# A change to a kernel

A Trainium2 kernel in Tile. Each change is traced through the code before it is run; then its result is given, and at the end why.

## The inputs

From the reference program:

~~~python
D_MODEL = 1024
BATCH = 1
SEQ = 256
DEPTH = 2
EPS = 1e-6
NEG_BIG = -1e30
CONV_A_WIDTH = D_MODEL
CONV_A_K = 3
ATTN_HEADS = 16
HEAD_DIM = 64
ATTN_WIDTH = ATTN_HEADS * HEAD_DIM
ROT_DIM = HEAD_DIM // 4
ROPE_THETA = 500000.0
DILATED_PATTERNS = ((128, 1), (512, 4), (2048, 16))
Q_BLOCK = 128
SSD_EXPAND = 2
SSD_WIDTH = SSD_EXPAND * D_MODEL
SSD_HEAD_DIM = 64
SSD_HEADS = SSD_WIDTH // SSD_HEAD_DIM
SSD_GROUPS = 4
SSD_STATE = 128
SSD_CONV_K = 5
SSD_CHUNK = 128
SSD_CONV_DIM = SSD_WIDTH + 2 * SSD_GROUPS * SSD_STATE
N_BRANCH = 3
D_FF = 4 * D_MODEL
IN_SIZES = (3 * CONV_A_WIDTH, 3 * ATTN_WIDTH, SSD_WIDTH, SSD_CONV_DIM, 2 * SSD_HEADS, N_BRANCH * D_MODEL)
D_IN_PROJ = 3 * CONV_A_WIDTH + 3 * ATTN_WIDTH + SSD_WIDTH + SSD_CONV_DIM + 2 * SSD_HEADS + N_BRANCH * D_MODEL
kernel_name = "hybrid_conv_dilattn_ssd_encoder"
_drawn_inputs = setup_inputs
def setup_inputs(seed: int = 0) -> dict:
    key = jax.random.key(seed)
    ks = jax.random.split(key, 20)
    f32 = jnp.float32
    nrm = lambda k, shape, scale: jax.random.normal(k, shape, f32) * scale
    x = jax.random.normal(ks[0], (BATCH, SEQ, D_MODEL), f32)
    offsets = jax.random.randint(ks[1], (BATCH, 1), 0, 1024, dtype=jnp.int32)
    positions = offsets + jnp.arange(SEQ, dtype=jnp.int32)[None, :]
    dt_init = jnp.exp(jax.random.uniform(ks[9], (DEPTH, 2, SSD_HEADS), f32, math.log(1e-3), math.log(1e-1)))
    return {
        "x": x,
        "positions": positions,
        "mix_norm_w": 1.0 + nrm(ks[2], (DEPTH, D_MODEL), 0.02),
        "w_in": nrm(ks[3], (DEPTH, D_MODEL, D_IN_PROJ), D_MODEL ** -0.5),
        "conv_a_w": nrm(ks[4], (DEPTH, CONV_A_K, CONV_A_WIDTH), CONV_A_K ** -0.5),
        "w_a_out": nrm(ks[5], (DEPTH, CONV_A_WIDTH, D_MODEL), CONV_A_WIDTH ** -0.5),
        "w_b_out": nrm(ks[6], (DEPTH, ATTN_WIDTH, D_MODEL), ATTN_WIDTH ** -0.5),
        "ssd_conv_w": nrm(ks[7], (DEPTH, SSD_CONV_K, SSD_CONV_DIM), SSD_CONV_K ** -0.5),
        "ssd_conv_b": nrm(ks[8], (DEPTH, SSD_CONV_DIM), 0.02),
        "ssd_a_log": jnp.log(jax.random.uniform(ks[10], (DEPTH, 2, SSD_HEADS), f32, 1.0, 16.0)),
        "ssd_dt_bias": dt_init + jnp.log(-jnp.expm1(-dt_init)),
        "ssd_d": 1.0 + nrm(ks[11], (DEPTH, SSD_HEADS), 0.02),
        "ssd_norm_w": 1.0 + nrm(ks[12], (DEPTH, SSD_WIDTH), 0.02),
        "w_c_out": nrm(ks[13], (DEPTH, SSD_WIDTH, D_MODEL), SSD_WIDTH ** -0.5),
        "w_o": nrm(ks[14], (DEPTH, D_MODEL, D_MODEL), D_MODEL ** -0.5),
        "mlp_norm_w": 1.0 + nrm(ks[15], (DEPTH, D_MODEL), 0.02),
        "w_ff1": nrm(ks[16], (DEPTH, D_MODEL, D_FF), D_MODEL ** -0.5),
        "w_ff2": nrm(ks[17], (DEPTH, D_FF, D_MODEL), D_FF ** -0.5),
        "final_norm_w": 1.0 + nrm(ks[18], (D_MODEL,), 0.02),
    }
def setup_inputs(seed=0):
    import zlib
    import numpy as np
    out = dict(_drawn_inputs(seed))
    spreads = {}
    factors = {'ssd_conv_b': 3.032, 'ssd_d': 8.0, 'ssd_norm_w': 4.662, 'final_norm_w': 2.91}
    for name, (base, spread) in spreads.items():
        noise = np.random.default_rng([zlib.crc32(name.encode()), seed]).standard_normal(out[name].shape)
        drawn = base * np.exp(spread * noise) if base else spread * noise
        out[name] = __import__('jax').numpy.asarray(drawn.astype(out[name].dtype))
    for name, factor in factors.items():
        out[name] = (out[name] * factor).astype(out[name].dtype)
    return out
~~~

## The kernel

This version passes the check below.

~~~python
import heapq
import math
from contextlib import ExitStack
import numpy as np
import concourse.bass as bass
import concourse.tile as tile
from concourse import mybir
from concourse._compat import with_exitstack
F32 = mybir.dt.float32
F32R = mybir.dt.float32r
I32 = mybir.dt.int32
AF = mybir.ActivationFunctionType
ALU = mybir.AluOpType
PSUM = bass.MemoryType.PSUM
P = 128
D = 1024
S = 256
DEPTH = 2
KT = 8
HEADS = 16
FF = 4 * D
EPS = 1e-6
C_MIXW, C_MLPW, C_CONVA, C_SCW, C_SCB, C_SNW, C_SD, C_DTB, C_ALOG, C_SGN = (
    0, 8, 16, 40, 160, 184, 200, 216, 217, 218)
NSMALL = 219
K_ID, K_CNT, K_TRI, K_MSK, K_INVF, K_ROT, K_ROTC, K_RSGN = (
    0, 128, 640, 1152, 1408, 1409, 1410, 1411)
NCONST = 1412
SWAP = [j + 8 if j < 8 else j - 8 if j < 16 else j for j in range(32)]
TWO_PI = 2.0 * math.pi
PRIO_W = 300
T2 = 4
ATT_DELAY = 5
SSD_EVERY = 3
CUM_BUFS = 4
Y_DELAY = 5
SSD_RESUME = 5
SSD_START = 4
GN_DELAY = 9, 9
GN_DELAY2 = 6, 5
def _bits(v, n):
    m, e = math.frexp(v)
    return math.ldexp(round(m * 2.0**n), e - n)
PI_1 = _bits(TWO_PI, 11)
PI_2 = _bits(TWO_PI - PI_1, 11)
PI_3 = TWO_PI - PI_1 - PI_2
class Slots:
    def __init__(self):
        self.now, self.seq, self.heap = 0, 0, []
    def launch(self, job, delay=0):
        heapq.heappush(self.heap, (self.now + delay, self.seq, job))
        self.seq += 1
    def tick(self):
        self.now += 1
        while self.heap and self.heap[0][0] <= self.now:
            _, seq, job = heapq.heappop(self.heap)
            d = next(job, None)
            if d is not None:
                heapq.heappush(self.heap, (self.now + max(d, 1), seq, job))
    def until(self, done):
        while not done():
            assert self.heap
            self.tick()
@with_exitstack
def trunk_kernel(ctx: ExitStack, tc: tile.TileContext, xT, pos, wst, wdt, small, fin, consts, out):
    nc = tc.nc
    PE, ACT, DVE, POOL = nc.tensor, nc.scalar, nc.vector, nc.gpsimd
    cpool = ctx.enter_context(tc.tile_pool(name="cpool", bufs=1))
    b8 = ctx.enter_context(tc.tile_pool(name="b8", bufs=11))
    wraw = ctx.enter_context(tc.tile_pool(name="wraw", bufs=4))
    wspl = ctx.enter_context(tc.tile_pool(name="wspl", bufs=3))
    tmp = ctx.enter_context(tc.tile_pool(name="tmp", bufs=1))
    dram = ctx.enter_context(tc.tile_pool(name="dram", bufs=1, space=bass.MemoryType.DRAM))
    psp = ctx.enter_context(tc.tile_pool(name="psp", bufs=1, space=PSUM))
    ctx.enter_context(tc.manual_schedule(engines={mybir.EngineType.PE}))
    x = cpool.tile([P, KT, S], F32, name="x")
    cst = cpool.tile([P, NCONST], F32, name="cst")
    cosT = cpool.tile([P, S], F32, name="cosT")
    posi = cosT.bitcast(I32)
    sm = [cpool.tile([P, NSMALL], F32, name=f"sm{l}") for l in range(DEPTH)]
    FIRST = 10**6
    def at(rank):
        return tc.high_priority(offset=FIRST - 10000 * rank)
    with at(0):
        nc.scalar.dma_start(sm[0][:, 0:C_MLPW], small[0][:, 0:C_MLPW])
    for k in range(0, 8, 2):
        with at(k):
            nc.sync.dma_start(x[:, k : k + 2, :], xT[:, k : k + 2, :])
    with at(8):
        nc.sync.dma_start(cst[:, K_ID:K_CNT], consts[:, K_ID:K_CNT])
    ident = cst[:, K_ID : K_ID + 128]
    cntm = cst[:, K_CNT : K_CNT + 512].rearrange("p (q k) -> p q k", q=2)
    tri = cst[:, K_TRI : K_TRI + 512].rearrange("p (j l) -> p j l", j=4)
    ones = cpool.tile([P, 2], F32, name="ones")
    POOL.memset(ones, 1.0)
    epsc = cpool.tile([P, 1], F32, name="epsc")
    POOL.memset(epsc, EPS)
    def held(gate, *loads):
        for dst, src in loads:
            POOL.tensor_copy(dst[:, 0:1], gate)
            nc.gpsimd.dma_start(dst, src)
    held(x[:, 7, 0:1], (sm[0][:, C_MLPW:NSMALL], small[0][:, C_MLPW:NSMALL]),
         (cst[:, K_MSK:NCONST], consts[:, K_MSK:NCONST]))
    msk = cst[:, K_MSK : K_MSK + 256].rearrange("p (d l) -> p d l", d=2)
    sinT = cpool.tile([P, S], F32, name="sinT")
    def bank(tag, bufs):
        return psp.tile([P, 512], F32, name=tag, tag=tag, bufs=bufs)
    def mmbank():
        return bank("mm", 4)
    def big(name, dt=F32R):
        return b8.tile([P, 8, 256], dt, name=name, tag="b8")
    def t2k(name):
        return tmp.tile([P, 2, 256], F32, name=name, tag="t2", bufs=T2)
    def halves(ps):
        return ps.rearrange("p (h s) -> p h s", h=2)
    slots = Slots()
    tick = slots.tick
    class Stream:
        def __init__(self, l):
            self.l, self.i = l, 0
        def load(self, src):
            rank = {(0, 1): 1, (0, 2): 3, (0, 3): 5}.get((self.l, self.i))
            n = 512 if rank else 1024
            raw = wraw.tile([P, 1024], F32, name="raw")
            for i in range(0, 1024, n):
                with at(rank + i // 512) if rank else tc.high_priority(offset=PRIO_W):
                    q = nc.scalar if rank == 1 and i == 0 else nc.sync
                    q.dma_start(raw[:, i : i + n], src[:, i : i + n])
            with at(rank) if rank else tc.high_priority(offset=PRIO_W):
                wh = wspl.tile([P, 1024], F32R, name="wh")
                wl = wspl.tile([P, 1024], F32R, name="wl")
                for i in range(0, 1024, n):
                    split_to(wh[:, i : i + n], wl[:, i : i + n], raw[:, i : i + n])
            return wh, wl
        def next(self):
            p, h = divmod(self.i, 2)
            self.i += 1
            return self.load(wst[self.l, p][:, h * 1024 : h * 1024 + 1024])
    def split_to(dst_h, dst_l, src):
        ACT.copy(dst_h, src)
        DVE.tensor_tensor(dst_l, src, dst_h.bitcast(F32), ALU.subtract)
    def product(ps, w, r, kts=range(8), first=True, last=True):
        wh, wl = (t.rearrange("p (k c) -> p k c", k=8) for t in w)
        rh, rl = r
        for kt in kts:
            PE.matmul(ps, wh[:, kt, :], rh[:, kt, :], start=first and kt == kts[0], stop=False,
                      skip_group_check=True)
            PE.matmul(ps, wh[:, kt, :], rl[:, kt, :], start=False, stop=False, skip_group_check=True)
            PE.matmul(ps, wl[:, kt, :], rh[:, kt, :], start=False, stop=last and kt == kts[-1],
                      skip_group_check=True)
            if kt % 4 == 3:
                tick()
    def chunks(st, n, r, kbs=None):
        ps = mmbank()
        for h in range(n):
            if kbs is None:
                product(ps[:, h * 256 : h * 256 + 256], st.next(), r)
            else:
                for kb in range(kbs):
                    product(ps[:, h * 256 : h * 256 + 256], st.next(), r[kb], range(8), kb == 0, kb == kbs - 1)
        return halves(ps)[:, 0:n, :]
    class Pairs:
        def __init__(self, name, n):
            self.t = [big(f"{name}{i}").rearrange("p (k q) s -> p k q s", q=2) for i in range(n)]
        def both(self, kt):
            return self.t[kt // 4][:, kt % 4].rearrange("p q s -> p (q s)")
        def part(self, kt, q, n=1):
            return self.t[kt // 4][:, kt % 4 : kt % 4 + n, q, :]
        def parts(self):
            return [(t[:, :, 0, :], t[:, :, 1, :]) for t in self.t]
    def crossed(st, r, kbs=1):
        ps = mmbank()
        for kb in range(kbs):
            wh, wl = (t.rearrange("p (k c) -> p k c", k=8) for t in st.next())
            for k in range(8):
                kt = 8 * kb + k
                PE.matmul(ps, wh[:, k, :], r.both(kt), start=kt == 0, stop=False, skip_group_check=True)
                PE.matmul(ps[:, 0:256], wl[:, k, :], r.part(kt, 0)[:, 0, :], start=False,
                          stop=kt == 8 * kbs - 1, skip_group_check=True)
                if k % 4 == 3:
                    tick()
        return ps
    def wide(st, r, sink, lag=0):
        rows = sum(h.shape[1] for h, _ in r)
        per = r[0][0].shape[1]
        for c in range(2):
            ps = [mmbank(), mmbank()]
            n = rows // 2
            ws = {}
            order = [(i, t) for i in range(n) for t in range(2)]
            for i, t in sorted(order, key=lambda a: (a[0] + lag * a[1], a[1])):
                if t == 0:
                    ws[i] = [t_.rearrange("p (k c) -> p k c", k=2) for t_ in st.next()]
                wh, wl = ws[i] if t == 0 else ws.pop(i)
                us = slice(t * 128, t * 128 + 128)
                for k in range(2):
                    kt = 2 * i + k
                    rh, rl = (t_[:, kt % per, us] for t_ in r[kt // per])
                    PE.matmul(ps[t], rh, wh[:, k, :], start=kt == 0, stop=False)
                    PE.matmul(ps[t], rh, wl[:, k, :], start=False, stop=False)
                    PE.matmul(ps[t], rl, wh[:, k, :], start=False, stop=kt == rows - 1)
                if i == n - 1:
                    sink(t, c, ps[t])
                tick()
    def half(tile_, t, c):
        v_ = tile_.rearrange("p a b -> p (a b)").rearrange("p (t c) -> p t c", t=2)
        return v_[:, t, c * 512 : c * 512 + 512]
    GROUPS = [(0, 2), (2, 2), (4, 2), (6, 1), (7, 1)]
    class Squares:
        def __init__(self):
            self.acc = tmp.tile([P, 2, 256], F32, name="sqa", bufs=2)
            self.n = 0
        def add(self, c):
            n = c.shape[1]
            if self.n == 0:
                assert n == 2
                ACT.activation(self.acc, c, AF.Square)
            else:
                sq = t2k("sq")
                ACT.activation(sq[:, 0:n, :], c, AF.Square)
                a = self.acc[:, 0:n, :]
                DVE.tensor_tensor(a, a, sq[:, 0:n, :], ALU.add)
            self.n += n
        def mean(self, n, sqrt):
            a = self.acc[:, 0, :]
            DVE.tensor_tensor(a, a, self.acc[:, 1, :], ALU.add)
            ps = bank("pt", 1)
            for t in range(2):
                PE.matmul(ps[:, t : t + 1], a[:, t * 128 : t * 128 + 128], ones[:, 0:1],
                          start=True, stop=True)
            ms = tmp.tile([P, 2], F32, name="ms", bufs=2)
            rs = tmp.tile([P, 2], F32, name="rs", bufs=2)
            if sqrt:
                ACT.activation(ms, ps[:, 0:2], AF.Sqrt, bias=epsc, scale=1.0 / n)
            else:
                DVE.tensor_scalar(ms, ps[:, 0:2], 1.0 / n, EPS, ALU.mult, ALU.add)
            DVE.reciprocal(rs, ms)
            return rs
    def bcast_tokens(rs):
        ps = bank("pt", 1)
        for t in range(2):
            PE.matmul(ps[:, t * 128 : t * 128 + 128], rs[:, t : t + 1].to_broadcast([P, P]), ident,
                      start=True, stop=True)
        return ps[:, 0:256]
    def scaled_split(dst, kt, wcol):
        h, lo = (dst.part(kt, q)[:, 0, :] for q in range(2)) if isinstance(dst, Pairs) else (
            t[:, kt, :] for t in dst)
        ACT.activation(h, x[:, kt, :], AF.Copy, scale=wcol)
        DVE.scalar_tensor_tensor(lo, x[:, kt, :], wcol, h.bitcast(F32), ALU.mult, ALU.subtract)
    def rotary_tables():
        pf = tmp.tile([P, S], F32, name="pf", tag="rt0")
        DVE.tensor_copy(pf, posi)
        ang = tmp.tile([P, S], F32, name="ang", tag="rt1")
        DVE.tensor_scalar(ang, pf, cst[:, K_INVF : K_INVF + 1], None, ALU.mult)
        MAG = 1.5 * 2.0**23
        k = tmp.tile([P, S], F32, name="rk", tag="rt2")
        DVE.tensor_scalar(k, ang, 1.0 / TWO_PI, MAG, ALU.mult, ALU.add)
        DVE.tensor_scalar(k, k, MAG, None, ALU.subtract)
        kh = tmp.tile([P, S], F32, name="rkh", tag="rt3")
        MAG2 = MAG * 4096.0
        DVE.tensor_scalar(kh, k, MAG2, None, ALU.add)
        DVE.tensor_scalar(kh, kh, MAG2, None, ALU.subtract)
        kl = tmp.tile([P, S], F32, name="rkl", tag="rt0")
        DVE.tensor_tensor(kl, k, kh, ALU.subtract)
        for kk, c in ((kh, PI_1), (kl, PI_1), (kh, PI_2), (kl, PI_2), (k, PI_3)):
            DVE.scalar_tensor_tensor(ang, kk, -c, ang, ALU.mult, ALU.add)
        lim = 3.1415925
        DVE.tensor_scalar(ang, ang, lim, -lim, ALU.min, ALU.max)
        sn = tmp.tile([P, S], F32, name="sn", tag="rt2")
        ACT.activation(sn, ang, AF.Sin)
        DVE.tensor_scalar(sinT, sn, cst[:, K_RSGN : K_RSGN + 1], None, ALU.mult)
        DVE.scalar_tensor_tensor(ang, ang, -1.0, ang, ALU.mult, ALU.max)
        DVE.tensor_scalar(ang, ang, -1.0, math.pi / 2, ALU.mult, ALU.add)
        cs = tmp.tile([P, S], F32, name="cs", tag="rt3")
        ACT.activation(cs, ang, AF.Sin)
        DVE.tensor_scalar(cosT, cs, cst[:, K_ROT : K_ROT + 1], cst[:, K_ROTC : K_ROTC + 1], ALU.mult, ALU.add)
    def final(st, r, r2):
        xt = big("xtok", F32).rearrange("p a b -> p (a b)").rearrange("p (t c) -> p t c", t=2)
        fw = big("finw", F32)[:, 0:4, :].rearrange("p a b -> p (a b)")
        nc.gpsimd.dma_start(fw, fin.to_broadcast([P, D]))
        ssq = tmp.tile([P, 2, 2], F32, name="ssq")
        ms = tmp.tile([P, 2], F32, name="msf")
        rs = tmp.tile([P, 2], F32, name="rsf")
        def turn_x():
            for t in range(2):
                for q in range(2):
                    tp = bank("s", 2)
                    for k in range(4):
                        PE.transpose(tp[:, k * 128 : k * 128 + 128],
                                     x[:, 4 * q + k, t * 128 : t * 128 + 128], ident)
                    ACT.copy(xt[:, t, q * 512 : q * 512 + 512], tp)
                    yield 1
        def sink(t, c, ps):
            h = slice(c * 512, c * 512 + 512)
            xv = xt[:, t, h]
            with tc.high_priority(offset=PRIO_W):
                DVE.scalar_tensor_tensor(xv, ps, r2[:, t : t + 1], xv, ALU.mult, ALU.add)
                sq = t2k("sq").rearrange("p a b -> p (a b)")
                ACT.activation(sq, xv, AF.Square, accum_out=ssq[:, t, c : c + 1])
                DVE.tensor_tensor(xv, xv, fw[:, h], ALU.mult)
            if c == 0:
                if t == 0:
                    load_sqrt(ssq[:, 0, 0:1])
                return
            s1 = ssq[:, t, 0:1]
            DVE.tensor_tensor(s1, s1, ssq[:, t, 1:2], ALU.add)
            ACT.activation(ms[:, t : t + 1], s1, AF.Sqrt, bias=epsc, scale=1.0 / D)
            DVE.reciprocal(rs[:, t : t + 1], ms[:, t : t + 1])
            ACT.activation(xt[:, t, 0:512], xt[:, t, 0:512], AF.Copy, scale=rs[:, t : t + 1])
            nc.scalar.dma_start(out[:, t, 0:512], xt[:, t, 0:512])
            DVE.tensor_scalar(xt[:, t, 512:1024], xt[:, t, 512:1024], rs[:, t : t + 1], None, ALU.mult)
            nc.sync.dma_start(out[:, t, 512:1024], xt[:, t, 512:1024])
        slots.launch(turn_x(), 2)
        wide(st, r, sink, 1)
        return None, None
    def layer(l, xw, squares):
        prm = sm[l]
        def col(c):
            return prm[:, c : c + 1]
        st = Stream(l)
        done = set()
        oy_free = [0]
        uh, ul = u = big("uh"), big("ul")
        norm = {}
        def norm_job():
            norm["rs"] = rs = squares.mean(D, True)
            yield 3
            pn = bcast_tokens(rs)
            for kt in range(KT):
                uf = tmp.tile([P, S], F32, name="uf", tag="cacc", bufs=4)
                DVE.scalar_tensor_tensor(uf, x[:, kt, :], col(C_MIXW + kt), pn, ALU.mult, ALU.mult)
                split_to(uh[:, kt, :], ul[:, kt, :], uf)
            if l == 0:
                held(uh[:, 7, 0:1].bitcast(F32), (posi, pos.to_broadcast([P, S])),
                     (cst[:, K_CNT:K_MSK], consts[:, K_CNT:K_MSK]), (sm[1], small[1]))
            done.add("u")
        slots.launch(norm_job(), 7)
        v = big("v", F32)
        vv = v.rearrange("p a b -> p (a b)").rearrange("p (t c) -> p t c", t=2)
        def v_sink(t, c, ps):
            slots.until(lambda: "rs" in norm)
            ACT.activation(half(v, t, c), ps, AF.Copy, scale=norm["rs"][:, t : t + 1])
        wide(st, [xw], v_sink)
        assert "u" in done
        ssd = {}
        def dt_job(ps):
            r_ = tmp.tile([P, S], F32, name="dt_r", tag="rt0")
            DVE.tensor_scalar(r_, ps, col(C_DTB), None, ALU.add)
            ab = tmp.tile([P, S], F32, name="dt_ab", tag="rt1")
            DVE.scalar_tensor_tensor(ab, r_, -1.0, r_, ALU.mult, ALU.max)
            ex = tmp.tile([P, S], F32, name="dt_ex", tag="rt2")
            ACT.activation(ex, ab, AF.Exp, scale=-1.0)
            zero = tmp.tile([P, 1], F32, name="zero")
            dtcol = tmp.tile([P, 1], F32, name="dtcol")
            DVE.tensor_scalar(zero, ab[:, 0:1], 0.0, None, ALU.min)
            ACT.activation(dtcol, col(C_ALOG), AF.Exp, bias=zero)
            DVE.tensor_tensor(dtcol, dtcol, col(C_SGN), ALU.mult)
            DVE.tensor_scalar(ab, ex, 2.0, None, ALU.add)
            rc = tmp.tile([P, S], F32, name="dt_rc", tag="rt3")
            DVE.reciprocal(rc, ab)
            DVE.tensor_tensor(ex, ex, rc, ALU.mult)
            w_ = tmp.tile([P, S], F32, name="dt_w", tag="rt1")
            DVE.tensor_tensor(w_, ex, ex, ALU.mult)
            pl = tmp.tile([P, S], F32, name="dt_p", tag="rt3")
            DVE.tensor_scalar(pl, w_, 1.0 / 15.0, None, ALU.mult)
            for c in (13.0, 11.0, 9.0, 7.0, 5.0, 3.0):
                DVE.scalar_tensor_tensor(pl, pl, 1.0 / c, w_, ALU.add, ALU.mult)
            DVE.scalar_tensor_tensor(pl, pl, 1.0, ex, ALU.add, ALU.mult)
            DVE.tensor_scalar(r_, r_, 0.0, None, ALU.max)
            DVE.scalar_tensor_tensor(pl, pl, 2.0, r_, ALU.mult, ALU.add)
            DVE.tensor_scalar(pl, pl, dtcol, None, ALU.mult)
            yield 16
            tp = bank("pt", 1)
            for t in range(2):
                PE.transpose(tp[:, t * 128 : t * 128 + 128], pl[:, t * 128 : t * 128 + 128], ident)
            tpv = tp[:, 0:256].rearrange("p (t c) -> p t c", t=2)
            dtt = tmp.tile([P, 2, 128], F32, name="dtt", tag="rt2")
            DVE.tensor_scalar(dtt[:, :, 0:64], tpv[:, :, 0:64], 1.18e-38, None, ALU.max)
            DVE.tensor_copy(dtt[:, :, 64:128], tpv[:, :, 64:128])
            lnd = tmp.tile([P, 2, 64], F32, name="lnd")
            ACT.activation(lnd, dtt[:, :, 0:64], AF.Ln)
            yield 6
            pc = bank("pt", 1)
            pcv = pc[:, 0:128].rearrange("p (t c) -> p t c", t=2)
            for t in range(2):
                for d in range(2):
                    PE.matmul(pcv[:, t, d * 32 : d * 32 + 32], tri[:, 2 * d + t, :],
                              dtt[:, t, 64 + d * 32 : 96 + d * 32], start=True, stop=True)
            bs = tmp.tile([P, 2, 64], F32, name="bs")
            DVE.tensor_tensor(bs, lnd, pcv, ALU.subtract)
            cum = tmp.tile([P, 2, 64], F32, name="cum", tag="rt1")
            DVE.tensor_copy(cum, pcv)
            yield 10
            tp = bank("pt", 1)
            for t in range(2):
                PE.transpose(tp[0:64, t * 128 : t * 128 + 128], cum[:, t, :], ident)
            cumT = tmp.tile([64, S], F32, name="cumT", tag="rt3")
            ACT.copy(cumT, tp[0:64, 0:256])
            cumd = dram.tile([32, 2, S], F32, name="cumd", bufs=2)
            for d in range(2):
                nc.sync.dma_start(cumd[:, 1 - d, :], cumT[32 * d : 32 * d + 32, :])
            ssd["bs"], ssd["cum"] = bs, cumd
            if l == 0:
                yield 4
                rotary_tables()
        ps = mmbank()[:, 0:256]
        product(ps, st.load(wdt[l]), u)
        slots.launch(dt_job(ps))
        xs = [big(f"xs{i}", F32) for i in range(2)]
        def xsr(ct):
            return xs[ct // 8][:, ct % 8, :]
        def conv5(raw, ps, wct):
            acc = tmp.tile([P, S], F32, name="cacc", bufs=4)
            wc = C_SCW + 5 * wct
            ACT.activation(acc, ps, AF.Identity, bias=col(C_SCB + wct), scale=col(wc + 2))
            for j in (0, 1, 3, 4):
                lo, hi = max(0, 2 - j), min(S, S + 2 - j)
                DVE.scalar_tensor_tensor(acc[:, lo:hi], raw[:, lo + j - 2 : hi + j - 2], col(wc + j),
                                         acc[:, lo:hi], ALU.mult, ALU.add)
            ACT.activation(raw, acc, AF.Silu)
        def decays(h):
            cr = tmp.tile([P, 4, P], F32, name="cr", bufs=CUM_BUFS)
            nc.scalar.dma_start(cr.rearrange("p (d t) l -> p d (t l)", d=2),
                              ssd["cum"][h : h + 1].to_broadcast([P, 2, S]))
            return cr
        def heads(ct):
            return [decays(2 * ct + j) for j in range(2)] if ct < 16 else None
        ahead, pend = [], []
        def ssd_pair(g, hp, xt, cb, ar, crs):
            bs = ssd["bs"]
            ct = 4 * g + hp
            while ct >= 3 and ("y", ct - 3) not in done:
                yield 1
            av = []
            for j in range(2):
                h = 2 * ct + j
                cr = crs[j]
                a = ar[(2 * ct + j) % len(ar)]
                av.append(a)
                lg = tmp.tile([P, 2, P], F32, name="lg", tag="cacc", bufs=4)
                POOL.tensor_tensor(lg, cr[:, 0::3, :], msk, ALU.add)
                DVE.tensor_tensor(cr[:, 1:3, :], cr[:, 1:3, :], msk, ALU.add)
                for t in range(2):
                    ACT.activation(lg[:, t, :], lg[:, t, :], AF.Exp,
                                   bias=bs[:, t, 32 * (1 - t) + h : 32 * (1 - t) + h + 1])
                for t in range(2):
                    ACT.activation(a[:, t * 256 : t * 256 + 256],
                                   cr[:, 2 - 2 * t : 4 - 2 * t, :].rearrange("p t l -> p (t l)"), AF.Exp,
                                   bias=bs[:, t, 32 * t + h : 32 * t + h + 1])
                ad = a.rearrange("p (q l) -> p q l", q=4)[:, 0::3, :]
                DVE.tensor_tensor(ad, ad, lg, ALU.add)
                DVE.tensor_tensor(a, a, cb, ALU.mult)
            ahead.append(heads(ct + 2))
            pend.append((hp, xt, av))
            if hp % 2:
                yield Y_DELAY
                while slots.now < oy_free[0]:
                    yield 1
                oy_free[0] = slots.now + 2
                y_products(g)
        def y_products(g):
            py = bank("oy", 1)
            two = [pend.pop(0) for _ in range(2)]
            for q, (hp, xt, av) in enumerate(two):
                for t in range(2):
                    for j in range(2):
                        PE.matmul(py[j * 64 : j * 64 + 64, q * 256 : q * 256 + 256],
                                  xt[:, t, hp * 128 + j * 64 : hp * 128 + j * 64 + 64],
                                  av[j][:, t * 256 : t * 256 + 256], start=t == 0, stop=t == 1)
            for q, (hp, xt, av) in enumerate(two):
                ct = 4 * g + hp
                xv = xsr(ct)
                DVE.scalar_tensor_tensor(xv, xv, col(C_SD + ct), py[:, q * 256 : q * 256 + 256],
                                         ALU.mult, ALU.add)
                done.add(("y", ct))
        def ssd_job():
            ar4 = big("ar", F32).rearrange("p (b c) s -> p b (c s)", b=4)
            ar2 = tmp.tile([P, 2, 512], F32, name="ar2")
            ar = [ar4[:, i, :] for i in range(4)] + [ar2[:, i, :] for i in range(2)]
            ahead.extend(heads(ct) for ct in range(2))
            for g in range(4):
                bc = bcs[g]
                xt = tmp.tile([P, 2, 512], F32, name="xt", bufs=2)
                cb = tmp.tile([P, 512], F32, name="cb", bufs=2)
                for t in range(2):
                    tx = bank("pt", 1)
                    for j in range(4):
                        PE.transpose(tx[:, j * 128 : j * 128 + 128],
                                     xsr(4 * g + j)[:, t * 128 : 128 + t * 128], ident)
                    with tc.high_priority(offset=PRIO_W):
                        ACT.copy(xt[:, t, :], tx)
                    if t == 0:
                        pb = bank("s", 2)
                        for i in range(2):
                            PE.matmul(pb[:, i * 256 : i * 256 + 256], bc[:, 0, i * 128 : i * 128 + 128],
                                      bc[:, 1, :], start=True, stop=True)
                        with tc.high_priority(offset=PRIO_W):
                            ACT.copy(cb, pb)
                        yield 1
                for hp in range(4):
                    while "qk" in done and ("att", SSD_RESUME) not in done:
                        yield 1
                    slots.launch(ssd_pair(g, hp, xt, cb, ar, ahead.pop(0)), 1)
                    yield SSD_EVERY
        bcs = []
        ah, al = big("ah"), big("al")
        for g in range(4):
            bc = tmp.tile([P, 2, 256], F32, name="bc", bufs=4)
            bcs.append(bc)
            y = chunks(st, 2, u)
            ACT.copy(bc, y)
            conv5(bc[:, 0, :], y[:, 0, :], 16 + g)
            conv5(bc[:, 1, :], y[:, 1, :], 20 + g)
            av = []
            for q in range(2):
                t_ = t2k("ca")
                ACT.copy(t_, chunks(st, 2, u))
                av.append(t_)
                c0 = 4 * g + 2 * q
                y = chunks(st, 2, u)
                ACT.copy(xs[c0 // 8][:, c0 % 8 : c0 % 8 + 2, :], y)
                for h in range(2):
                    conv5(xsr(c0 + h), y[:, h, :], c0 + h)
            bgt, ca = av
            cx = t2k("cx")
            DVE.tensor_tensor(cx, chunks(st, 2, u), ca, ALU.mult)
            for h in range(2):
                wc = C_CONVA + 3 * (2 * g + h)
                DVE.tensor_scalar(ca[:, h, :], cx[:, h, :], col(wc + 1), None, ALU.mult)
                DVE.scalar_tensor_tensor(ca[:, h, 1:S], cx[:, h, 0 : S - 1], col(wc), ca[:, h, 1:S],
                                         ALU.mult, ALU.add)
                DVE.scalar_tensor_tensor(ca[:, h, 0 : S - 1], cx[:, h, 1:S], col(wc + 2), ca[:, h, 0 : S - 1],
                                         ALU.mult, ALU.add)
            DVE.tensor_tensor(ca, ca, bgt, ALU.mult)
            split_to(ah[:, 2 * g : 2 * g + 2, :], al[:, 2 * g : 2 * g + 2, :], ca)
        slots.launch(ssd_job(), SSD_START)
        mix = big("mix", F32)
        def gate(dst):
            wide(st, [u], lambda t, c, ps: ACT.activation(half(dst, t, c), ps, AF.Tanh, scale=0.5))
        ga = big("ga", F32)
        gate(ga)
        wide(st, [(ah, al)], lambda t, c, ps: DVE.scalar_tensor_tensor(
            half(mix, t, c), half(ga, t, c), 1.0, ps, ALU.add, ALU.mult))
        bh, bl = big("bh"), big("bl")
        scr = big("scr", F32).rearrange("p (b c) s -> p b c s", b=4)
        values = []
        def attention(c, qk):
            scs, prts = [], []
            sps = [bank("s", 2), bank("s", 2)]
            for t in range(2):
                for j in range(2):
                    rows = slice(j * 64, j * 64 + 64)
                    PE.matmul(sps[j][:, t * 256 : t * 256 + 256], qk[rows, 0, t * 128 : t * 128 + 128],
                              qk[rows, 1, :], start=True, stop=True)
            for j, sp in enumerate(sps):
                sc = scr[:, (2 * c + j) % 4]
                scs.append(sc)
                mx = tmp.tile([P, 2], F32, name="mx", bufs=4)
                den = tmp.tile([P, 2], F32, name="den", bufs=4)
                rden = tmp.tile([P, 2], F32, name="rden", bufs=4)
                for t in range(2):
                    DVE.tensor_tensor_reduce(sc[:, t, :], sp[:, t * 256 : t * 256 + 256], cntm[:, t, :],
                                             1.0, -3.0e38, ALU.add, ALU.max, mx[:, t : t + 1])
                DVE.tensor_scalar(mx, mx, -0.125, None, ALU.mult)
                for t in range(2):
                    ACT.activation(sc[:, t, :], sc[:, t, :], AF.Exp, bias=mx[:, t : t + 1], scale=0.125,
                                   accum_out=den[:, t : t + 1])
                DVE.reciprocal(rden, den)
                for t in range(2):
                    ACT.activation(sc[:, t, :], sc[:, t, :], AF.Copy, scale=rden[:, t : t + 1])
            yield 2
            yield 3
            for j in range(2):
                tp = bank("pt", 1)
                for kb in range(2):
                    for t in range(2):
                        PE.transpose(tp[:, kb * 256 + t * 128 : kb * 256 + t * 128 + 128],
                                     scs[j][:, t, kb * 128 : kb * 128 + 128], ident)
                prt = tmp.tile([P, 512], F32, name="prt", tag="prt" if c % 2 else "sqa", bufs=2)
                prts.append(prt)
                with tc.high_priority(offset=PRIO_W):
                    ACT.copy(prt, tp)
                yield 2 + j
            values.append(prts)
            if c % 2 == 0:
                return
            while slots.now < oy_free[0]:
                yield 1
            oy_free[0] = slots.now + 2
            po = bank("oy", 1)
            for q in range(2):
                prts = values.pop(0)
                for kb in range(2):
                    for j in range(2):
                        hd = 2 * (c - 1 + q) + j
                        PE.matmul(po[j * 64 : j * 64 + 64, q * 256 : q * 256 + 256],
                                  vv[:, kb, hd * 64 : hd * 64 + 64],
                                  prts[j][:, kb * 256 : kb * 256 + 256], start=kb == 0, stop=kb == 1)
            two = slice(c - 1, c + 1)
            with tc.high_priority(offset=PRIO_W):
                ACT.copy(bh[:, two, :], halves(po))
                DVE.tensor_tensor(bl[:, two, :], halves(po), bh[:, two, :].bitcast(F32), ALU.subtract)
            done.add(("att", c - 1))
            done.add(("att", c))
            if c == 7:
                done.add("attention")
        done.add("qk")
        cosb = cosT.unsqueeze(1).to_broadcast([P, 2, 256])
        sinb = sinT.unsqueeze(1).to_broadcast([P, 2, 256])
        for c in range(8):
            psv = chunks(st, 2, u)
            qk = tmp.tile([P, 2, 256], F32, name="qk", bufs=2)
            sw = t2k("sw")
            DVE.tensor_tensor(qk, psv, cosb, ALU.mult)
            DVE.stream_shuffle(sw, psv, SWAP)
            DVE.tensor_tensor(sw, sw, sinb, ALU.mult)
            DVE.tensor_tensor(qk, qk, sw, ALU.add)
            slots.launch(attention(c, qk), ATT_DELAY)
        def gated_add(g_):
            def sink(t, c, ps):
                th, m = half(g_, t, c), half(mix, t, c)
                DVE.scalar_tensor_tensor(th, th, 1.0, ps, ALU.add, ALU.mult)
                DVE.tensor_tensor(m, m, th, ALU.add)
            return sink
        gb = big("gb", F32)
        gate(gb)
        slots.until(lambda: "attention" in done)
        wide(st, [(bh, bl)], gated_add(gb))
        ch = [big(f"ch{i}") for i in range(2)]
        cl = [big(f"cl{i}") for i in range(2)]
        def group_norm(g, xg, sq):
            last = g == 3
            with tc.high_priority(offset=2 * PRIO_W if last else 0):
                rs = sq.mean(512, True)
            yield GN_DELAY2[last]
            with tc.high_priority(offset=2 * PRIO_W if last else 0):
                pn = bcast_tokens(rs)
                for j in range(4):
                    ct = 4 * g + j
                    xv = xg[:, j, :]
                    DVE.scalar_tensor_tensor(xv, xv, col(C_SNW + ct), pn, ALU.mult, ALU.mult)
                    split_to(ch[ct // 8][:, ct % 8, :], cl[ct // 8][:, ct % 8, :], xv)
            done.add(("norm", g))
        for g in range(4):
            xg = xs[g // 2][:, (4 * g) % 8 : (4 * g) % 8 + 4, :]
            sq = Squares()
            for q in range(2):
                sz = t2k("sz")
                ACT.activation(sz, chunks(st, 2, u), AF.Silu)
                slots.until(lambda: ("y", 4 * g + 2 * q + 1) in done and ("y", 4 * g + 2 * q) in done)
                xq = xg[:, 2 * q : 2 * q + 2, :]
                DVE.tensor_tensor(xq, xq, sz, ALU.mult)
                sq.add(xq)
            slots.launch(group_norm(g, xg, sq), GN_DELAY[g == 3])
        gc = big("gc", F32)
        gate(gc)
        slots.until(lambda: ("norm", 3) in done)
        mh, ml = big("mh"), big("ml")
        mixv = mix.rearrange("p a b -> p (a b)").rearrange("p (t c) -> p t c", t=2)
        def turn(kt, n):
            tp = bank("s", 2)
            for k in range(n):
                for t in range(2):
                    PE.transpose(tp[:, k * 256 + t * 128 : k * 256 + t * 128 + 128],
                                 mixv[:, t, (kt + k) * 128 : (kt + k) * 128 + 128], ident)
            tv = halves(tp)[:, 0:n, :]
            with tc.high_priority(offset=2 * PRIO_W):
                ACT.mul(mh[:, kt : kt + n, :], tv, 0.5)
                DVE.scalar_tensor_tensor(ml[:, kt : kt + n, :], tv, 0.5, mh[:, kt : kt + n, :].bitcast(F32),
                                         ALU.mult, ALU.subtract)
        def turn_job(c):
            for k in range(2):
                turn(4 * c + 2 * k, 2)
                yield 1
            done.add(("mix", c))
        add_c = gated_add(gc)
        def c_sink(t, c, ps):
            with tc.high_priority(offset=2 * PRIO_W if c else 0):
                add_c(t, c, ps)
            if t == 1 and c == 0:
                slots.launch(turn_job(0), 6)
        wide(st, [(ch[0], cl[0]), (ch[1], cl[1])], c_sink, 1)
        xm = Pairs("xm", 2)
        sq = Squares()
        m = mh, ml
        head = [st.next() for _ in range(3)]
        ps = [mmbank(), mmbank()]
        outs = [ps[i // 2][:, (i % 2) * 256 : (i % 2) * 256 + 256] for i in range(4)]
        for i in range(2):
            product(outs[i], head[i], m, range(0, 4), i == 0, False)
        turn(4, 2)
        turn(6, 2)
        product(outs[2], head[2], m, range(0, 4), True, False)
        for i in range(2):
            product(outs[i], head[i], m, range(4, 8), False, True)
        for c0, n in GROUPS:
            if c0 == 0:
                y = halves(ps[0])
            elif c0 == 2:
                product(outs[2], head[2], m, range(4, 8), False, True)
                product(outs[3], st.next(), m)
                y = halves(ps[1])
            else:
                y = chunks(st, n, m)
            xv = x[:, c0 : c0 + n, :]
            DVE.tensor_tensor(xv, xv, y, ALU.add)
            for kt in range(c0, c0 + n):
                scaled_split(xm, kt, col(C_MLPW + kt))
            sq.add(xv)
        last = l + 1 == DEPTH
        r2 = {}
        def mlp_norm():
            rs = sq.mean(D, False)
            if last:
                r2["t"] = rs
            else:
                yield 3
                r2["c"] = tmp.tile([P, S], F32, name="r2", tag="rt0")
                ACT.copy(r2["c"], bcast_tokens(rs))
        slots.launch(mlp_norm(), 4)
        sr = Pairs("sr", 8)
        for c2 in range(16):
            r1 = t2k("r1")
            for h in range(2):
                ps = crossed(st, xm)
                ACT.copy(r1[:, h, :], ps[:, 256:512])
                DVE.tensor_tensor(r1[:, h, :], r1[:, h, :], ps[:, 0:256], ALU.add)
            hs, ls = (sr.part(2 * c2, q, 2) for q in range(2))
            DVE.scalar_tensor_tensor(r1, r1, 0.0, r1, ALU.max, ALU.mult)
            ACT.copy(hs, r1)
            DVE.tensor_tensor(ls, r1, hs.bitcast(F32), ALU.subtract)
        assert r2
        if last:
            return final(st, sr.parts(), r2["t"])
        nxt = big("xwh"), big("xwl")
        squares = Squares()
        for c0, n in GROUPS:
            t2 = t2k("t2")[:, 0:n, :]
            for h in range(n):
                ps = crossed(st, sr, 4)
                ACT.copy(t2[:, h, :], ps[:, 256:512])
                DVE.tensor_tensor(t2[:, h, :], t2[:, h, :], ps[:, 0:256], ALU.add)
            DVE.tensor_tensor(t2, t2, r2["c"].unsqueeze(1).to_broadcast([P, n, 256]), ALU.mult)
            xv = x[:, c0 : c0 + n, :]
            DVE.tensor_tensor(xv, xv, t2, ALU.add)
            for kt in range(c0, c0 + n):
                scaled_split(nxt, kt, sm[l + 1][:, C_MIXW + kt : C_MIXW + kt + 1])
            squares.add(xv)
            if c0 == 4:
                load_sqrt(squares.acc[:, 0, 0:1])
        return nxt, squares
    warm = cpool.tile([P, 1], F32, name="warm")
    def load_sqrt(a):
        ACT.activation(warm, a, AF.Sqrt)
    load_sqrt(epsc)
    zeros = tmp.tile([P, S], F32, name="zeros", tag="rt0")
    DVE.memset(zeros, 0.0)
    idle = bank("s", 2)
    for i in range(5):
        PE.matmul(idle[:, 0:256], zeros[:, 0:128], zeros, start=True, stop=True)
    xw = big("xwh"), big("xwl")
    squares = Squares()
    for kt in range(KT):
        with at(kt):
            scaled_split(xw, kt, sm[0][:, C_MIXW + kt : C_MIXW + kt + 1])
    for c2 in range(4):
        squares.add(x[:, 2 * c2 : 2 * c2 + 2, :])
    for l in range(DEPTH):
        xw, squares = layer(l, xw, squares)
def _blocks(w):
    k, n = w.shape
    return w.reshape(k // 1024, 8, P, n // P, P).transpose(3, 0, 2, 1, 4)
def _wide(w):
    k = w.shape[0]
    return list(w.reshape(k // 256, 2, P, 2, 512).transpose(3, 0, 2, 1, 4).reshape(k // 128, P, 1024))
def _weight_stream(w_in, w_a, w_b, w_c, w_o, w1, w2, last):
    seq = []
    oa, oq, oz, ox, og = 0, 3072, 6144, 8192, 11328
    inb = {o: _blocks(w_in[:, o : o + n])[:, 0] for o, n in
           ((oa, 3072), (oq, 2048), (oz, 2048), (ox, 3072))}
    xb, ab = inb[ox], inb[oa]
    seq += _wide(w_in[:, oq + 2048 : oq + 3072])
    for g in range(4):
        seq += [xb[16 + g], xb[20 + g], ab[2 * g], ab[2 * g + 1]]
        seq += [xb[4 * g], xb[4 * g + 1], ab[8 + 2 * g], ab[9 + 2 * g]]
        seq += [xb[4 * g + 2], xb[4 * g + 3], ab[16 + 2 * g], ab[17 + 2 * g]]
    seq += _wide(w_in[:, og : og + 1024]) + _wide(w_a)
    for c in range(8):
        seq += [inb[oq][c], inb[oq][8 + c]]
    seq += _wide(w_in[:, og + 1024 : og + 2048]) + _wide(w_b)
    seq += list(inb[oz]) + _wide(w_in[:, og + 2048 : og + 3072]) + _wide(w_c)
    for w in (w_o, w1) + (() if last else (w2,)):
        wb = _blocks(w)
        for c in range(wb.shape[0]):
            seq += list(wb[c])
    if last:
        seq += _wide(w2)
    n = len(seq)
    out = np.empty((n // 2, P, 2, 1024), np.float32)
    for i, b in enumerate(seq):
        out[i // 2, :, i % 2, :] = b.reshape(P, 1024)
    return out.reshape(n // 2, P, 2048)
def _constants():
    c = np.zeros((P, NCONST), np.float32)
    i = np.arange(P)
    c[:, K_ID : K_ID + 128] = np.eye(P)
    q = np.arange(S)[:, None]
    k = np.arange(S)[None, :]
    cnt = (np.abs(q - k) <= 64).astype(np.int64) + (q % 4 == k % 4) + (q % 16 == k % 16)
    lg = np.where(cnt > 0, 8.0 * np.log(np.maximum(cnt, 1)), -1e30).astype(np.float32)
    c[:, K_CNT : K_CNT + 512] = lg.reshape(2, P, S).transpose(1, 0, 2).reshape(P, 512)
    t, l = i[:, None], i[None, :]
    for j, m in enumerate((-(t > l).astype(np.float32), t <= l, t >= l, -(t < l).astype(np.float32))):
        c[:, K_TRI + 128 * j : K_TRI + 128 * j + 128] = m
    c[:, K_MSK : K_MSK + 128] = np.where(l <= t, 0.0, -1e30)
    c[:, K_MSK + 128 : K_MSK + 256] = np.where(l >= t, 0.0, -1e30)
    inv = np.array([1.0, 0.1939227432012558, 0.03760603070259094, 0.007292664609849453, 0.0014142135623842478,
                    0.00027424818836152554, 5.3182957344688475e-05, 1.0313385246263351e-05], np.float32)
    d = i % 64
    rot = d < 16
    c[:, K_INVF] = np.where(rot, inv[d % 8], 0.0)
    c[:, K_ROT] = rot
    c[:, K_ROTC] = ~rot
    c[:, K_RSGN] = np.where(d < 8, -1.0, np.where(rot, 1.0, 0.0))
    return c
def _cm(v):
    return np.moveaxis(v.reshape(v.shape[:-1] + (-1, P)), -1, 0)
def kernel(**inputs):
    import concourse.bacc as bacc
    from concourse.bass_utils import run_bass_kernel_spmd
    a = {k: np.asarray(v) for k, v in inputs.items()}
    wst = np.stack([
        _weight_stream(a["w_in"][l], a["w_a_out"][l], a["w_b_out"][l], a["w_c_out"][l], a["w_o"][l],
                       a["w_ff1"][l], a["w_ff2"][l], l + 1 == DEPTH) for l in range(DEPTH)])
    dtw = a["w_in"][:, :, 11264:11328]
    dtw = np.concatenate([dtw, dtw], axis=2)
    wdt = np.stack([_blocks(dtw[l])[0, 0].reshape(P, 1024) for l in range(DEPTH)])
    small = np.zeros((DEPTH, P, NSMALL), np.float32)
    for l in range(DEPTH):
        s = small[l]
        s[:, C_MIXW : C_MIXW + 8] = _cm(a["mix_norm_w"][l])
        s[:, C_MLPW : C_MLPW + 8] = _cm(a["mlp_norm_w"][l])
        s[:, C_CONVA : C_CONVA + 24] = _cm(a["conv_a_w"][l]).transpose(0, 2, 1).reshape(P, 24)
        s[:, C_SCW : C_SCW + 120] = _cm(a["ssd_conv_w"][l]).transpose(0, 2, 1).reshape(P, 120)
        s[:, C_SCB : C_SCB + 24] = _cm(a["ssd_conv_b"][l])
        s[:, C_SNW : C_SNW + 16] = _cm(a["ssd_norm_w"][l])
        s[:, C_SD : C_SD + 16] = _cm(np.repeat(a["ssd_d"][l], 64))
        s[:, C_DTB] = np.tile(a["ssd_dt_bias"][l].reshape(64), 2)
        s[64:, C_ALOG] = a["ssd_a_log"][l].reshape(64)
        s[:64, C_SGN] = 1.0
        s[64:, C_SGN] = -1.0
    fin = np.ascontiguousarray(a["final_norm_w"].reshape(1, D))
    xT = np.ascontiguousarray(a["x"][0].T.reshape(KT, P, S).transpose(1, 0, 2))
    pos = np.ascontiguousarray(a["positions"].reshape(1, S))
    feeds = [("xT", xT), ("pos", pos), ("wst", wst), ("wdt", wdt), ("small", small), ("fin", fin),
             ("consts", _constants())]
    nc = bacc.Bacc("TRN2", target_bir_lowering=False, num_devices=1)
    arrays, args = {}, []
    for name, arr in feeds:
        arr = np.ascontiguousarray(arr)
        arrays[f"in_{name}_dram"] = arr
        args.append(nc.dram_tensor(f"in_{name}_dram", arr.shape, mybir.dt.from_np(arr.dtype),
                                   kind="ExternalInput").ap())
    args.append(nc.dram_tensor("out_0_dram", (P, 2, D), F32, kind="ExternalOutput").ap())
    with tile.TileContext(nc) as tc:
        trunk_kernel(tc, *args)
    r = run_bass_kernel_spmd(nc, [arrays], core_ids=[0])
    o = np.asarray(r.results[0]["out_0_dram"]).reshape(P, 2, D)
    return np.ascontiguousarray(o.transpose(1, 0, 2).reshape(1, S, D))
~~~

## The check

Each version is built for the chip and then run in the instruction-level simulator with its race detector on. The run must end, and the outputs must be finite and agree with the reference within bounds. A version can fail by a data race, a semaphore race, a deadlock, NaN or inf, wrong values, a read of memory that it has not written, or a refusal by the build. The simulator fills memory that was never written with NaN and refuses most reads of bytes that still belong to an earlier tile. Tile gives a tile its slot at its first write; tiles of one tag take their slots in the order in which the code first writes them, while other ready work may be reordered; a deadlock over slots is found when the kernel is built.

## Change 1, to the kernel above

~~~diff
--- before.py
+++ after.py
@@ -543,7 +543,27 @@
             half(mix, t, c), half(ga, t, c), 1.0, ps, ALU.add, ALU.mult))
         bh, bl = big("bh"), big("bl")
         scr = big("scr", F32).rearrange("p (b c) s -> p b c s", b=4)
-        values = []
+        values, ready = [], []
+        def apply_values(c):
+            ready.remove(c)
+            oy_free[0] = slots.now + 2
+            po = bank("oy", 1)
+            for q in range(2):
+                prts = values.pop(0)
+                for kb in range(2):
+                    for j in range(2):
+                        hd = 2 * (c - 1 + q) + j
+                        PE.matmul(po[j * 64 : j * 64 + 64, q * 256 : q * 256 + 256],
+                                  vv[:, kb, hd * 64 : hd * 64 + 64],
+                                  prts[j][:, kb * 256 : kb * 256 + 256], start=kb == 0, stop=kb == 1)
+            two = slice(c - 1, c + 1)
+            with tc.high_priority(offset=PRIO_W):
+                ACT.copy(bh[:, two, :], halves(po))
+                DVE.tensor_tensor(bl[:, two, :], halves(po), bh[:, two, :].bitcast(F32), ALU.subtract)
+            done.add(("att", c - 1))
+            done.add(("att", c))
+            if c == 7:
+                done.add("attention")
         def attention(c, qk):
             scs, prts = [], []
             sps = [bank("s", 2), bank("s", 2)]
@@ -552,6 +572,8 @@
                     rows = slice(j * 64, j * 64 + 64)
                     PE.matmul(sps[j][:, t * 256 : t * 256 + 256], qk[rows, 0, t * 128 : t * 128 + 128],
                               qk[rows, 1, :], start=True, stop=True)
+            if ready and slots.now >= oy_free[0]:
+                apply_values(ready[0])
             for j, sp in enumerate(sps):
                 sc = scr[:, (2 * c + j) % 4]
                 scs.append(sc)
@@ -584,26 +606,16 @@
             values.append(prts)
             if c % 2 == 0:
                 return
+            ready.append(c)
+            for _ in range(0 if c == 7 else 4):
+                yield 1
+                if c not in ready:
+                    return
             while slots.now < oy_free[0]:
                 yield 1
-            oy_free[0] = slots.now + 2
-            po = bank("oy", 1)
-            for q in range(2):
-                prts = values.pop(0)
-                for kb in range(2):
-                    for j in range(2):
-                        hd = 2 * (c - 1 + q) + j
-                        PE.matmul(po[j * 64 : j * 64 + 64, q * 256 : q * 256 + 256],
-                                  vv[:, kb, hd * 64 : hd * 64 + 64],
-                                  prts[j][:, kb * 256 : kb * 256 + 256], start=kb == 0, stop=kb == 1)
-            two = slice(c - 1, c + 1)
-            with tc.high_priority(offset=PRIO_W):
-                ACT.copy(bh[:, two, :], halves(po))
-                DVE.tensor_tensor(bl[:, two, :], halves(po), bh[:, two, :].bitcast(F32), ALU.subtract)
-            done.add(("att", c - 1))
-            done.add(("att", c))
-            if c == 7:
-                done.add("attention")
+                if c not in ready:
+                    return
+            apply_values(c)
         done.add("qk")
         cosb = cosT.unsqueeze(1).to_broadcast([P, 2, 256])
         sinb = sinT.unsqueeze(1).to_broadcast([P, 2, 256])
~~~

### Trace

1. The diff hunk by hunk.
- Hunk 1: adds the list `ready` and moves the value products into `apply_values(c)`. It touches PSUM bank tag `oy` (1 buffer), `vv`, the `prt` tiles popped from `values`, `bh`, `bl`, `oy_free` and `done`.
- Hunk 2: inside `attention`, after the score matmuls into two `s` banks, `if ready and slots.now >= oy_free[0]: apply_values(ready[0])`.
- Hunk 3: an odd `c` appends itself to `ready`, waits up to four ticks (none for `c == 7`), leaves if another job already applied it, and otherwise applies it itself. No shape, tag or buffer count changes. The time at which the `prt` tiles are last read changes.

2. The new function's operands. Matmul operands, slices and the `ACT.copy` / `DVE.tensor_tensor` pair are the old ones with `c` as a parameter. `vv`, `bh`, `bl`, `values`, `done` and `oy_free` are all bound before the call. With `c = 1`, `hd` is 0..3 and `two` is slice(0, 2). Operands and indices are legal.

3. Can one pair be applied twice or never? `ready.remove(c)` comes first, and every waiting path tests `if c not in ready: return`. For `c = 7` the four-tick loop is skipped and the job applies it after the `oy_free` test. Each pair is applied once. `values` holds the older pair first, and `ready[0]` is the older pair. That closes.

4. Tick arithmetic. `product` calls `tick()` at `kt` 3 and 7, so `chunks(st, 2, u)` makes 4 ticks. `attention(c)` is launched after each chunk with `ATT_DELAY` 5. With attention(0) starting at tick 0, attention(c) starts at 4c. `yield 2` and `yield 3` lead to 4c+5, where head j=0 transposes into `bank("pt", 1)` and copies with `ACT.copy(prt, tp)`. `yield 2 + j` puts j=1 at 4c+7 and `values.append(prts)` at 4c+10. The jobs do not call `tick` themselves, and the chunk loop has no `until`, so these times are exact.

5. First trips in the old code:
- c=0: `prt` at ticks 5 and 7, tag `sqa`, both of its 2 slots.
- c=1: `prt` at ticks 9 and 11, tag `prt`, both slots; append at 14.
- c=2: j=0 at tick 13, j=1 at tick 15, tag `sqa` again.
- The products of pair (0, 1) run at tick 14, if `oy` is free.

So the old PE order is: transposes of c=2 j=0 (13), value products of pair (0,1) (14), transposes of c=2 j=1 (15). The copy for c=2 j=0 needs an `sqa` slot from c=0. The products at 14 read c=0's tiles for the last time and precede the j=1 transposes on PE, so the chain advances.

6. The same trips in the new code. At tick 14, `ready.append(1)` runs and the job yields 1. It wakes at 15, finds 1 still in `ready`, and yields again. Can another attention start apply it before the j=1 transposes of c=2? Starts are at 4c: attention(3) starts at 12, before the append, when `ready` is empty; attention(4) starts at 16. No start falls at 14 or 15. The earliest `apply_values(1)` is therefore tick 16, from attention(4), or tick 18 from the job itself.

7. PE order now: c=2 j=0 transposes (tick 13), c=2 j=1 transposes (tick 15), attention(4)'s score matmuls and then `apply_values(1)` (tick 16). PE is named in `tc.manual_schedule(engines={mybir.EngineType.PE})`, so its instructions keep code order. The Trainium skill also states that matmuls start and complete in program order.

8. Does the j=1 transpose need anything from the later products?
- It writes the next `pt` tile. The tag has 1 buffer, held by c=2 j=0's `tp` until `ACT.copy(prt, tp)` has read it.
- That copy is the first write of c=2's first `sqa` tile. The tag has `bufs=2`, both held by c=0's `prts[0]` and `prts[1]`.
- Those are read only by the matmuls in `apply_values(1)`, which are later on PE.

The cycle is: PE j=1 transpose → `pt` slot → ACT copy → `sqa` slot → value matmuls → PE j=1 transpose.

9. Is there an escape through more slots or a different tag? `tag="prt" if c % 2 else "sqa"` gives `sqa` for c=2, and the declared count is `bufs=2`. `Squares.acc` carries the same name and only takes slots from the tag. Raising ACT's priority does not help, since the copy lacks a slot rather than a turn. `high_priority` does not move PE work under the manual schedule. No escape is found.

10. Is it only the first pair? For odd c in general, `ready` is set at 4c+10, the next even job's j=1 is at 4c+11, and the first chance to apply is attention(c+3) at 4c+12. Pair c=3: ready 22, j=1 of c=4 at 23, attention(6) at 24. Pair c=5: ready 30, j=1 of c=6 at 31; attention(8) does not exist, so the job applies at 34. All three would close the same cycle. c=7 has no following job, so it does not.

11. Remaining places. The `s` banks: the score matmuls are emitted before the call, and the softmax readers run on DVE, so the added PE work leaves those banks' dependencies intact. The `oy` bank still has one tile at a time, its slot ordered by Tile's releases. `ssd_job` resumes on `("att", 5)`, which is set later than before, but nothing in that wait is lost. None of these produces an earlier fault.

12. Weighing. Values, indices and ordering of results are sound. The slot cycle of step 8 is fixed by code order on PE and by declared buffer counts, and is reached in layer 0 at the first pair on every schedule. It should be found as a slot deadlock when the kernel is built.

Verdict before the run: it deadlocks (chance of passing: 4 in 100).

### Result

The version deadlocked.

~~~text
DeadlockException: Deadlock detected!
Tile cr_3961 (needed by I-3962, InstDMACopy from kernel.py::423) is waiting for a slot of tag 'cr' (without tag= or offset=, a tile's tag is its name) of pool 'tmp' (bufs=4); all of that tag's slots are held by cr_3837, cr_3839, cr_3896, cr_3898.
Tile prt_3298 (needed by I-3299, InstTensorCopy from kernel.py::604) is waiting for a slot of tag 'sqa' of pool 'tmp' (bufs=2); all of that tag's slots are held by prt_3080, prt_3117.
Tile pt_3330 (needed by I-3331, InstMatmult from kernel.py::599) is waiting for a slot of tag 'pt' (without tag= or offset=, a tile's tag is its name) of pool 'psp' (bufs=1); all of that tag's slots are held by pt_3293.
Tile wh_3531 (needed by I-3533, InstTensorCopy from kernel.py::140) is waiting for a slot of tag 'wh' (without tag= or offset=, a tile's tag is its name) of pool 'wspl' (bufs=3); all of that tag's slots are held by wh_3346, wh_3422, wh_3466.
Tile raw_3717 (needed by I-3718, InstDMACopy from kernel.py::128) is waiting for a slot of tag 'raw' (without tag= or offset=, a tile's tag is its name) of pool 'wraw' (bufs=4); all of that tag's slots are held by raw_3529, raw_3575, raw_3639, raw_3664.
If the tiles on a line above must be live at the same time, raise bufs= for their tag or give some of them another tag.
  line 877, in kernel: with tile.TileContext(nc) as tc:
~~~

## Trying a fix

Step 8 found it: prt_3298 lacks an `sqa` slot because prt_3080 and prt_3117 hold both, and pt_3330 waits behind pt_3293. A repair must issue each pair's products before the next job's second transposes, while keeping them at an attention start.

~~~diff
--- before.py
+++ after.py
@@ -603,10 +603,10 @@
                 with tc.high_priority(offset=PRIO_W):
                     ACT.copy(prt, tp)
-                yield 2 + j
+                yield 1 if c % 2 and j else 2 + j
             values.append(prts)
             if c % 2 == 0:
                 return
             ready.append(c)
-            for _ in range(0 if c == 7 else 4):
+            for _ in range(0 if c == 7 else 2):
                 yield 1
                 if c not in ready:
~~~

An odd job appends at 4c+8, ahead by sequence number of attention(c+2), which then applies the pair after its scores. The fallback comes at 4c+10, still before the transposes at 4c+11, if `oy_free` allows. No tile or buffer is added. The remaining risk is `ssd_job` resuming at tick 28 and meeting the later attention jobs in another order over `pt` and `s`; its own slots follow the same spacing, so passing is likely. Chance of passing: 88 in 100.

The patched version passed the check.

The run confirms that the build no longer deadlocks and the outputs hold; it was simulated, not run on a chip. The patch cures the fault and keeps the products at an attention start for pairs 1, 3 and 5, but gives up the delay: by the tick count they come in the tick of the append, 4c+8, two ticks before their place in the unchanged kernel, 4c+10. It tests neither edit alone. "must" is too strong: more `sqa` slots were untried. "then applies the pair" fails for `c == 7`, and "resuming at tick 28" should be 29.

## Why change 1 failed

The deciding rule, that a tile waits until a slot of its tag is free, is in the message; PE's fixed code order comes from `tc.manual_schedule`. Before the change, an odd job issued its products in the tick of its append, one tick ahead of the next job's second transposes, with `oy` free. That order kept the last reads of the even head pair's `prt` tiles ahead of the transposes.

On a chip. The build stops while the instructions are being ordered, so no program exists and nothing reaches a chip.

The trace in hindsight. Steps 6 to 8 decided it, and they hold.

Step 5's tick 14 rests on the condition it states, that `oy` is free. By the tick count it is met: the last SSD products before it, those of ct 6 and 7, come 8 ticks before `attention(0)` starts, and `ssd_job` then waits on `"qk" in done`.

Step 9 looks for an escape through the slot counts as declared; more slots were not tried. Step 10's later pairs, 3 and 5, were not shown to block, since the build stopped first. In the patched version all pairs pass. That the blocked pair is c=2 rests on the tick count; the message does not name c.

To carry over. When matmuls are delayed on a manually ordered PE queue, check that no instruction now ahead of them waits, through a chain of slots, for tiles that those matmuls are the last to read.
